# A change to a kernel

A Trainium2 kernel in raw Bass. Each change is traced through the code before it is run; then its result is given, and at the end why.

## The inputs

From the reference program:

~~~python
D_MODEL = 1024
BATCH = 1
SEQ = 512
DEPTH = 2
N_MIXERS = 2
N_GDN_LAYERS = (DEPTH + 1) // 2
N_DIFF_LAYERS = DEPTH // 2
GDN_HEADS = 8
GDN_DK = 128
GDN_DV = 128
GDN_QK = GDN_HEADS * GDN_DK
GDN_V = GDN_HEADS * GDN_DV
GDN_CONV = 4
GDN_CHUNK = 64
GDN_IN = 2 * GDN_QK + 2 * GDN_V + 2 * GDN_HEADS
DIFF_HEADS = 8
DIFF_HD = D_MODEL // (2 * DIFF_HEADS)
DIFF_IN = 3 * D_MODEL
DIFF_Q_BLOCK = 128
ROPE_THETA = 10000.0
FFN_HIDDEN = 2816
FFN_CONV = 3
DEEPNORM_ALPHA = (2.0 * DEPTH) ** 0.25
DEEPNORM_BETA = (8.0 * DEPTH) ** -0.25
LN_EPS = 1e-5
RMS_EPS = 1e-6
kernel_name = "hybrid_gdn_diffattn_convffn_deepnorm"
_drawn_inputs = setup_inputs
def setup_inputs(seed: int = 0) -> dict:
    key = jax.random.key(seed)
    ks = jax.random.split(key, 24)
    f32 = jnp.float32
    nrm = lambda k, shape, s: jax.random.normal(k, shape, f32) * s
    x = jax.random.normal(ks[0], (BATCH, SEQ, D_MODEL), f32)
    offset = jax.random.randint(ks[1], (BATCH, 1), 0, 4096, dtype=jnp.int32)
    positions = offset + jnp.arange(SEQ, dtype=jnp.int32)[None, :]
    ng, nd = N_GDN_LAYERS, N_DIFF_LAYERS
    conv_ch = 2 * GDN_QK + GDN_V
    dt = jnp.exp(jax.random.uniform(ks[2], (ng, GDN_HEADS), f32, math.log(1e-3), math.log(1e-1)))
    return {
        "x": x,
        "positions": positions,
        "gdn_w_in": nrm(ks[3], (ng, D_MODEL, GDN_IN), D_MODEL ** -0.5),
        "gdn_conv_w": nrm(ks[4], (ng, GDN_CONV, conv_ch), GDN_CONV ** -0.5),
        "gdn_a_log": jnp.log(jax.random.uniform(ks[5], (ng, GDN_HEADS), f32, 1.0, 16.0)),
        "gdn_dt_bias": dt + jnp.log(-jnp.expm1(-dt)),
        "gdn_norm_w": 1.0 + nrm(ks[6], (ng, GDN_DV), 0.02),
        "gdn_w_out": nrm(ks[7], (ng, GDN_V, D_MODEL), GDN_V ** -0.5 * DEEPNORM_BETA),
        "diff_w_in": nrm(ks[8], (nd, D_MODEL, DIFF_IN), D_MODEL ** -0.5),
        "diff_lam_q1": nrm(ks[9], (nd, DIFF_HD), 0.1),
        "diff_lam_k1": nrm(ks[10], (nd, DIFF_HD), 0.1),
        "diff_lam_q2": nrm(ks[11], (nd, DIFF_HD), 0.1),
        "diff_lam_k2": nrm(ks[12], (nd, DIFF_HD), 0.1),
        "diff_subln_w": 1.0 + nrm(ks[13], (nd, 2 * DIFF_HD), 0.02),
        "diff_w_out": nrm(ks[14], (nd, D_MODEL, D_MODEL), D_MODEL ** -0.5 * DEEPNORM_BETA),
        "ffn_w_up": nrm(ks[15], (DEPTH, D_MODEL, 2 * FFN_HIDDEN), D_MODEL ** -0.5),
        "ffn_conv_w": nrm(ks[16], (DEPTH, FFN_CONV, 2 * FFN_HIDDEN), FFN_CONV ** -0.5),
        "ffn_conv_b": nrm(ks[17], (DEPTH, 2 * FFN_HIDDEN), 0.01),
        "ffn_w_down": nrm(ks[18], (DEPTH, FFN_HIDDEN, D_MODEL), FFN_HIDDEN ** -0.5 * DEEPNORM_BETA),
        "ln_mix_g": 1.0 + nrm(ks[19], (DEPTH, D_MODEL), 0.02),
        "ln_mix_b": nrm(ks[20], (DEPTH, D_MODEL), 0.01),
        "ln_ffn_g": 1.0 + nrm(ks[21], (DEPTH, D_MODEL), 0.02),
        "ln_ffn_b": nrm(ks[22], (DEPTH, D_MODEL), 0.01),
    }
def setup_inputs(seed=0):
    import zlib
    import numpy as np
    out = dict(_drawn_inputs(seed))
    spreads = {}
    factors = {'gdn_norm_w': 24.165,
     'diff_lam_q1': 34.724,
     'diff_lam_k1': 50.096,
     'diff_lam_k2': 33.04,
     'diff_subln_w': 24.876,
     'ffn_conv_b': 8.0,
     'ln_mix_b': 3.1,
     'ln_ffn_b': 3.054,
     'diff_lam_q2': 8.0}
    for name, (base, spread) in spreads.items():
        noise = np.random.default_rng([zlib.crc32(name.encode()), seed]).standard_normal(out[name].shape)
        drawn = base * np.exp(spread * noise) if base else spread * noise
        out[name] = __import__('jax').numpy.asarray(drawn.astype(out[name].dtype))
    for name, factor in factors.items():
        out[name] = (out[name] * factor).astype(out[name].dtype)
    return out
~~~

## The kernel

This version passes the check below. Parts that the changes do not touch are left out, as marked.

~~~python
from contextlib import ExitStack
import itertools
import math
import numpy as np
import concourse.bass as bass
from concourse import mybir
F32 = mybir.dt.float32
F32R = mybir.dt.float32r
BF16 = mybir.dt.bfloat16
I32 = mybir.dt.int32
ALU = mybir.AluOpType
ACT = mybir.ActivationFunctionType
AX = mybir.AxisListType
ds = bass.ds
P = 128
T = 512
NT = T // P
D = 1024
KT = D // P
HEADS = 8
PAIRS = HEADS // 2
HD = 64
FFN = 2816
JT = FFN // P
DEPTH = 2
ALPHA = (2.0 * DEPTH) ** 0.25
LN_EPS = 1e-5
RMS_EPS = 1e-6
F32_MAX = float(np.finfo(np.float32).max)
ROOT_MAX = 1.8446e19
SMALL = 2.0 ** -8
LAM_INIT = 0.8 - 0.6 * math.exp(-0.3)
SLOT = 1024
RAW = 2
WS = 4
LEVELS = [2, 4, 8, 16, 32, 64]
GDN_AHEAD = HEADS - 1
ATT_AHEAD = HEADS - 2
ATT_FILL = [(1, 0, 0), (3, 0, 1), (6, 0, 2), (8, 0, 3), (10, 1, 0), (11, 1, 1), (12, 1, 2), (13, 1, 3), (14, 0, 4),
            (14, 1, 4), (15, 0, 5), (15, 1, 5)]
# ... lines 41 to 47 left out
C_GDN_OUT = C_GDN_IN + 4 * HEADS
C_UP = [C_GDN_OUT + HEADS, 0]
C_DOWN = [C_UP[0] + 2 * JT, 0]
C_V = C_DOWN[0] + JT
C_QK = C_V + KT
C_ATT_OUT = C_QK + 2 * HEADS
# ... lines 54 to 61 left out
def numbered(keys):
    return {k: i + 1 for i, k in enumerate(keys)}, len(keys)
LV = [f"{k}{s}" for s in LEVELS for k in ("P", "T", "TT") if (k, s) != ("T", LEVELS[-1])]
PE_AT, PE_N = numbered(["kk", "qk", "kt", "lt", "vt"] + LV
                       + ["v0", "w", "S0", "v1", "S1", "v2", "S2", "v3", "o", "ms"])
DVE_AT, DVE_N = numbered(["L", "T0a", "T0", "A", "Rw", "kd", "Rv"] + LV + ["S0", "S1", "S2", "o1", "og", "hi", "lo"])
ACT_AT, ACT_N = numbered(["DDr", "DTr", "DD", "DT", "er", "LT", "v0", "w", "v1", "v2", "v3", "sq", "ln", "rms"])
POOL_AT, POOL_N = numbered(["qd", "mA", "TTa", "TT"])
ORDER = (3, 0, 1, 2)
IA, IA_N = numbered(["q tap", "q silu", "q sq", "k tap", "k silu", "k sq", "q ln", "k ln", "v tap",
                     "q exp", "k exp", "v silu"])
ID, ID_N = numbered(["q1", "q2", "k1", "k2", "v1", "v2", "q norm", "k norm"])
# ... lines 74 to 83 left out
def build(nc, a):
    ctx = ExitStack()
    with ctx:
# ... lines 87 to 106 left out
        after = sb("after", [P, P])
# ... lines 108 to 110 left out
        mean_h = sb("mean_h", [P, P])
        swap = sb("swap", [P, P])
        ident_16 = sb("ident_16", [P, P], BF16)
        causal_16 = sb("causal_16", [P, P], BF16)
# ... lines 115 to 134 left out
        free_at = {"y": y_at, "uh0": uh_at, "ul0": ul_at, "uh": uh_at + HEADS * T * 4, "ul": ul_at + HEADS * T * 4}
        def place(region, slot, name, shape, dt=F32):
            return nc.alloc_sbuf_tensor_at(name, shape, dt, offset=free_at[region] + slot * slot_bytes)
        rows = place("uh", 0, "rows", [P, 5, P])
        w_ab = place("uh", 2, "w_ab", [P, KT, 2 * HEADS])
        wab_hi = place("uh0", 0, "wab_hi", [P, KT, P], F32R)
        wab_lo = place("uh0", 2, "wab_lo", [P, KT, P], F32R)
        abT = place("uh0", 4, "abT", [P, T])
        from_mid = place("uh0", 5, "from_mid", [P, P])
        gcol_t = place("uh0", 7, "gcol_t", [P, P])
        ang, turns = place("y", 4, "ang", [P, T]), place("y", 5, "turns", [P, T])
        pos_i = place("y", 6, "pos_i", [P, T], I32)
        lamp = place("y", 7, "lamp", [P, 2, HD])
        acc_a = place("y", 0, "acc_a", [P, 2, T])
        acc_b = place("y", 2, "acc_b", [P, 2, T])
        qT, kT, vT, gT = ([place("y", 4 * e + i, f"{n}T{e}", [P, T]) for e in BOTH] for i, n in enumerate("qkvg"))
        sq_q = place("uh", 13, "sq_q", [P, T])
        sq_k = place("ul", 13, "sq_k", [P, T])
        sq_qk = [sq_q, sq_k]
        def pair(name, slot, shape=(P, NT, P)):
            return [place("uh", slot, f"{name}0", list(shape)), place("ul", slot, f"{name}1", list(shape))]
        PB, ROW, KD, ER, DT, DD, LT, TM, TT, RW, RV, QD = (pair(n, i) for i, n in enumerate(
            ["PB", "ROW", "KD", "ER", "DT", "DD", "LT", "TM", "TT", "RW", "RV", "QD"]))
        WN, AT, LM = ROW, DT, DD
        S_V = pair("SV", 12, (P, 2, P))
        v_tok = place("y", 0, "v_tok", [P, NT, D])
# ... lines 161 to 167 stand in the diff
        Pm = [place("ul", 4 + i, f"Pm{i}", [P, T]) for i in range(2)]
        PTs = [place("ul", 6 + i, f"PTs{i}", [P, T]) for i in range(2)]
# ... lines 170 to 176 stand in the diff
            place("y", 2, "gdn_lo3", [P, SLOT], F32R)]
        att_hi = [place("y", 0, "att_hi0", [P, SLOT], F32R), place("y", 4, "att_hi1", [P, SLOT], F32R),
                  place("uh", 0, "att_hi2", [P, SLOT], F32R), place("uh", 4, "att_hi3", [P, SLOT], F32R)]
        att_lo = [place("y", 2, "att_lo0", [P, SLOT], F32R), place("y", 6, "att_lo1", [P, SLOT], F32R),
                  place("uh", 2, "att_lo2", [P, SLOT], F32R), place("uh", 11, "att_lo3", [P, SLOT], F32R)]
        def chunk_at(c):
            for base, hi, lo in ((C_GDN_OUT, gdn_hi, gdn_lo), (C_ATT_OUT, att_hi, att_lo)):
                if base + WS <= c < base + HEADS:
                    return hi[c - base - WS], lo[c - base - WS]
            return w_hi[:, c % WS, :], w_lo[:, c % WS, :]
        bank = [ctx.enter_context(nc.psum_tensor(f"bank{i}", [P, T], F32)) for i in range(8)]
# ... lines 188 to 203 left out
        lam_dve, lam_act = sem("lam_dve"), sem("lam_act")
# ... lines 205 to 210 left out
        t_pe, t_dve, t_act, v_head = sem("t_pe"), sem("t_dve"), sem("t_act"), sem("v_head")
        rot_pe, rope_pool, rope_head = sem("rot_pe"), sem("rope_pool"), sem("rope_head")
        n_sq, n_sum, n_std, n_dve = sem("n_sq"), sem("n_sum"), sem("n_std"), sem("n_dve")
# ... lines 214 to 217 left out
        def wait_done(eng, stage, tb, half):
            kind, count = DONE[stage, tb, half]
            eng.wait_ge(tb_done if kind == "half" else chunk_done, count)
# ... lines 221 to 227 left out
        att_nw = vec[:, 0, 89:90]
        neg_lam = small[:, 4:5]
        att_w = small[:, 5:6]
        bias_rms = eps[:, 0:1]
        bias_ln = eps[:, 1:2]
        bias_rms_small = eps[:, 2:3]
# ... lines 234 to 253 left out
        def hold_lo(dve, c):
            dve.wait_ge(hi_ready, c + 1)
            hi, lo = chunk_at(c)
# ... lines 257 to 266 left out
        def _(sp):
            def load(base, it, r, src, first=False):
# ... lines 269 to 271 left out
                dst = raw[:, (base + r) % RAW, 0:nk * nn].rearrange("p (k n) -> p k n", k=nk)
                sp.dma_start(dst, src).then_inc(raw_loaded[(base + r) % RAW], 16)
# ... lines 274 to 294 left out
            def param(dst, src, loaded=params_loaded):
                sp.dma_start(dst, src).then_inc(loaded, 16)
# ... lines 297 to 374 left out
        def _(pool):
# ... lines 376 to 421 left out
            pool.wait_ge(lam_dve, LAM_DVE)
            with pool.Fori(0, PAIRS) as it:
                for e in BOTH:
                    h = 2 * it + e
                    own = 1 + h * POOL_N
# ... lines 427 to 429 left out
                    pool.wait_ge(in_dve, 1 + ID_N * h + ID["q norm"])
                    nc.gpsimd.tensor_tensor(QD[e][:, :, :], qT[e][:, :].rearrange("p (n t) -> p n t", n=NT),
                                            ER[e][:, :, :], ALU.mult).then_inc(d_pool, 1)
                    pool.wait_ge(d_dve, D_DVE0 + h * DVE_N + DVE_AT["A"])
                    nc.gpsimd.tensor_tensor(AT[e][:, :, :], AT[e][:, :, :], rep(upto[:, :]),
                                            ALU.mult).then_inc(d_pool, 1)
                    pool.wait_ge(d_act, from_act + ACT_AT["LT"])
                    nc.gpsimd.tensor_tensor(TT[e][:, :, :], LT[e][:, :, :], rep(level1T[:, :]),
                                            ALU.mult).then_inc(d_pool, 1)
                    pool.wait_ge(d_pool, own + POOL_AT["TTa"])
                    nc.gpsimd.tensor_tensor(TT[e][:, :, :], TT[e][:, :, :], rep(ident[:, :]),
                                            ALU.add).then_inc(d_pool, 1)
            def affine(i):
                for tb in range(POOL_TB):
# ... lines 444 to 447 left out
                    nc.gpsimd.tensor_tensor(y, y, gb[:, 0, :], ALU.mult).then_inc(ln_pool, 1)
                    pool.wait_ge(ln_pool, LP_N * i + LP["g", tb])
                    nc.gpsimd.tensor_tensor(y, y, gb[:, 1, :], ALU.add).then_inc(ln_pool, 1)
            affine(0)
            affine(1)
# ... lines 453 to 459 stand in the diff
                nc.gpsimd.tensor_copy(vh[:, :, :], v_tok[:, :, ds(g * P, P)]).then_inc(v_head, 1)
            rope_cos(0, 0)
            rope_cos(0, 1)
            take_v(0)
            with pool.Fori(0, HEADS - 1) as h:
                for kind in range(2):
                    rope_cos(h + 1, kind)
                pool.wait_ge(t_pe, 1 + TP_N * h + TP["pv"])
# ... lines 468 to 471 left out
        def _(act):
            def hi(j, tb):
# ... lines 474 to 478 left out
            hi(0, 0)
            hi(0, 1)
            split_hi(act, 0, 0, 0)
            hi(0, 2)
            hi(0, 3)
# ... lines 484 to 501 left out
            nc.scalar.activation(z, z, ACT.Exp, scale=-1.0).then_inc(ab_act, 1)
            nc.scalar.activation(ab[:, 1, :, HEADS:], b_in, ACT.Exp, scale=-1.0).then_inc(ab_act, 1)
            act.wait_ge(ab_act, 1)
            nc.scalar.activation(z, z, ACT.Ln, bias=ones[:, 0:1]).then_inc(ab_act, 1)
            nc.scalar.activation(heads_row[:, 0, :], heads_row[:, 0, :], ACT.Exp).then_inc(ab_act, 1)
            act.wait_ge(ab_dve, 5)
            nc.scalar.activation(b_in, ab[:, 1, :, HEADS:], ACT.Ln).then_inc(ab_act, 1)
            act.wait_ge(ab_psum, 6)
            nc.scalar.activation(bege[:, :, :], bank[2][:, 64:96].rearrange("p (n h) -> p n h", n=NT),
                                 ACT.Exp).then_inc(ab_act, 1)
            nc.scalar.activation(kdecs[:, :, :], bank[2][:, 96:128].rearrange("p (n h) -> p n h", n=NT),
                                 ACT.Exp).then_inc(ab_act, 1)
            act.wait_ge(lam_dve, 2)
            nc.scalar.activation(small[:, 2:4], small[:, 0:2], ACT.Exp).then_inc(lam_act, 1)
            def tap(h, r):
                act.wait_ge(chunk_done, 4 * h + r + 1)
                act.wait_ge(in_act, 1 + IA_N * h + (IA["q silu"] if r == 3 else 0))
                nc.scalar.activation(scr[:, r % 2, :], bank[r % 2][:, :], ACT.Copy,
                                     scale=gcw(3, (r - 1) * 8 + h)).then_inc(in_act, 1)
            def silu(h, e, r):
                dst = (qT, kT, vT)[r - 1][e]
                wait_read(act, r, 2 * h + r // 2)
                nc.scalar.activation(dst[:, :], scr[:, r % 2, :], ACT.Silu).then_inc(in_act, 1)
                if r < 3:
                    act.wait_ge(in_act, 1 + IA_N * h + IA["qk"[r - 1] + " silu"])
                    nc.scalar.activation(sq_qk[r - 1][:, :], dst[:, :], ACT.Square).then_inc(in_act, 1)
            def norm_ln(h, e, i):
                act.wait_ge(in_sums, 2 * h + i + 1)
                nc.scalar.activation(sq_qk[i][:, :], X(e, i)[:, :], ACT.Ln, bias=bias_rms).then_inc(in_act, 1)
            def norm_exp(h, i):
                act.wait_ge(in_act, 1 + IA_N * h + IA["qk"[i] + " ln"])
                nc.scalar.activation(sq_qk[i][:, :], sq_qk[i][:, :], ACT.Exp, scale=-0.5).then_inc(in_act, 1)
            def step(h, e, more):
# ... lines 535 to 540 left out
                for dst, col, sign, key in ((DD, neg_col, 1.0, "DDr"), (DT, gcol, -1.0, "DTr")):
                    for n in range(NT):
                        ins = nc.scalar.activation(dst[e][:, n, :], ROW[e][:, n, :], ACT.Relu,
                                                   bias=col[:, n, ds(h, 1)], scale=sign)
                    ins.then_inc(d_act, 1)
                for dst, key in ((DD, "DDr"), (DT, "DTr")):
                    act.wait_ge(d_act, 1 + h * ACT_N + ACT_AT[key])
                    nc.scalar.activation(dst[e][:, :, :], dst[e][:, :, :], ACT.Exp, scale=-1.0).then_inc(d_act, 1)
# ... lines 549 to 569 left out
                nc.scalar.activation(WN[e][:, :, :], v3(X(e, 0)), ACT.Copy, scale=-1.0).then_inc(d_act, 1)
# ... lines 571 to 585 left out
                nc.scalar.activation(rms, X(e, 0)[:, :], ACT.Ln, bias=bias_rms).then_inc(d_act, 1)
# ... lines 587 to 590 left out
                nc.scalar.activation(rms, rms, ACT.Exp, scale=-0.5).then_inc(d_act, 1)
# ... lines 592 to 611 left out
            def deviation(i, tb):
                act.wait_ge(ln_dve, LN_N * i + LN["mv", tb])
                nc.scalar.activation(std[:, tb:tb + 1], mv[:, tb, 1:2], ACT.Sqrt, bias=bias_ln).then_inc(ln_act, 1)
# ... lines 615 to 656 left out
            def ffn(l):
                def tiles(it):
                    for r in range(4):
# ... lines 660 to 667 left out
                        nc.scalar.activation(acc, b[:, :], ACT.Identity, bias=fcb(l, t),
                                             scale=fcw(l, 2, t)).then_inc(f_act, 1)
# ... lines 670 to 689 left out
            def take(g, kind):
                act.wait_ge(chunk_done, C_QK + 2 * g + kind + 1)
                if not (isinstance(g, int) and g == 0):
                    act.wait_ge(rope_pool, 2 * g + kind - 1)
                nc.scalar.activation(qk_raw[kind][:, :], bank[kind][:, :], ACT.Copy,
                                     scale=(HD ** -0.5 if kind == 0 else 1.0)).then_inc(bank_read[kind], 1)
            def step(it, r):
                h = 2 * it + r
                more = not (isinstance(h, int) and h == HEADS - 1)
                def exps(qb):
                    W = (qb + 1) * P
                    for c in range(2):
                        act.wait_ge(t_dve, 1 + h * TD_N + TD["max", qb, c])
                        nc.scalar.activation(Eb[qb % 2][c][:, 0:W], bank[4 + 2 * (qb % 2) + c][:, 0:W], ACT.Exp,
                                             bias=att_col[:, qb % 2, 0, c:c + 1],
                                             accum_out=att_col[:, qb % 2, 1, c:c + 1]).then_inc(t_act, 1)
                def turned_p(qb):
# ... lines 707 to 712 stand in the diff
                if not more:
                    split_hi(act, C_QK, it, 2 * r + 4)
                turned_p(0)
                if not more:
                    split_hi(act, C_QK, it, 2 * r + 5)
                exps(2)
                turned_p(1)
                if not more:
# ... lines 721 to 723 left out
                if more:
# ... lines 725 to 728 left out
                turned_p(3)
                if not more:
                    hold_hi(act, C_ATT_OUT + 6, (rope_head, R_DVE0 + RD_N * h + RD["kr"]))
                    hold_hi(act, C_ATT_OUT + 7, (rope_head, R_DVE0 + RD_N * h + RD["kr"]))
                act.wait_ge(n_dve, ND_N * h + ND["oc"])
# ... lines 734 to 742 stand in the diff
            step(0, 0)
            with act.Fori(0, PAIRS - 1) as it:
                for r in (1, 2):
                    step(it, r)
            step(0, HEADS - 1)
# ... lines 748 to 751 left out
        def _(dve):
            nc.vector.memset(eps[:, 0:1], RMS_EPS)
            nc.vector.memset(eps[:, 2:3], RMS_EPS * SMALL * SMALL)
            nc.vector.memset(small[:, :], 0.0)
            for i, s in enumerate([*bank_read, in_act, in_dve, d_pe, d_dve, d_act, d_pool, f_act, f_dve,
                                   t_pe, t_dve, t_act, rope_head]):
                start = D_DVE0 if s is d_dve else R_DVE0 if s is rope_head else 1
                nc.vector.memset(scr[:, 0, i:i + 1], 0.0).then_inc(s, start)
            nc.vector.memset(eps[:, 1:2], LN_EPS).then_inc(eps_ready, 1)
            def lo(j, tb):
# ... lines 762 to 765 left out
            lo(0, 0)
            lo(0, 1)
            split_lo(dve, 0, 0, 0)
            lo(0, 2)
            lo(0, 3)
# ... lines 771 to 777 left out
            nc.vector.tensor_scalar(ang[:, :], ang[:, :], inv_f[:, 0:1], None, ALU.mult).then_inc(rope_dve, 1)
            def table(t, shift, k):
                dve.wait_ge(rope_dve, k)
                nc.vector.tensor_scalar(turns[:, :], ang[:, :], 1.0 / TWO_PI, shift, ALU.mult, ALU.add).then_inc(rope_dve, 1)
                dve.wait_ge(rope_dve, k + 1)
                nc.vector.tensor_scalar(turns[:, :], turns[:, :], ROUND, ROUND, ALU.add, ALU.subtract).then_inc(rope_dve, 1)
                src = ang
                for i, part in enumerate(two_pi_parts()):
                    dve.wait_ge(rope_dve, k + 2 + i)
                    nc.vector.scalar_tensor_tensor(t[:, :], turns[:, :], -part, src[:, :], ALU.mult,
                                                   ALU.add).then_inc(rope_dve, 1)
                    src = t
                dve.wait_ge(rope_dve, k + 6)
                nc.vector.tensor_scalar(t[:, :], t[:, :], shift * TWO_PI, 3.1415925, ALU.add, ALU.min).then_inc(rope_dve, 1)
# ... lines 792 to 806 left out
            nc.vector.tensor_tensor(a_in, a_in, row, ALU.add).then_inc(ab_dve, 1)
            dve.wait_ge(ab_dve, 2)
            nc.vector.scalar_tensor_tensor(z, a_in, -1.0, a_in, ALU.mult, ALU.max).then_inc(ab_dve, 1)
            nc.vector.tensor_scalar(a_in, a_in, 0.0, None, ALU.max).then_inc(ab_dve, 1)
            dve.wait_ge(ab_act, 2)
            nc.vector.tensor_scalar(ab[:, 1, :, HEADS:], ab[:, 1, :, HEADS:], 1.0, F32_MAX, ALU.add,
                                    ALU.min).then_inc(ab_dve, 1)
            dve.wait_ge(ab_dve, 5)
            nc.vector.reciprocal(beta[:, :, :], ab[:, 1, :, HEADS:]).then_inc(ab_dve, 1)
            dve.wait_ge(ab_act, 4)
            nc.vector.tensor_tensor(a_in, a_in, z, ALU.add).then_inc(ab_dve, 1)
            dve.wait_ge(ab_dve, 7)
            nc.vector.scalar_tensor_tensor(gdec[:, :, :], a_in, -1.0,
                                           heads_row[:, 0, :].unsqueeze(1).to_broadcast([P, NT, HEADS]),
                                           ALU.mult, ALU.mult).then_inc(ab_dve, 1)
# ... lines 822 to 827 left out
            nc.vector.tensor_tensor(bege[:, :, :], bege[:, :, :], beta[:, :, :], ALU.mult).then_inc(ab_dve, 1)
            for i in range(2):
                ins = nc.vector.tensor_tensor(lamp[:, i, :], lamv[:, 2 * i, :], lamv[:, 2 * i + 1, :], ALU.mult)
            ins.then_inc(lam_dve, 1)
            dve.wait_ge(lam_dve, 1)
            nc.vector.tensor_reduce(small[:, 0:2], lamp[:, :, :], AX.X, ALU.add).then_inc(lam_dve, 1)
            dve.wait_ge(lam_act, 1)
            nc.vector.tensor_tensor(small[:, 6:7], small[:, 3:4], small[:, 2:3], ALU.subtract).then_inc(lam_dve, 1)
# ... lines 836 to 842 stand in the diff
                if j == 0:
                    dve.wait_ge(in_act, 1 + IA_N * h + IA[name + " tap"])
                else:
                    dve.wait_ge(in_dve, 1 + ID_N * h + ID[f"{name}{j}"])
                ins = nc.vector.scalar_tensor_tensor(acc[:, sh:T], bank[r % 2][:, 0:T - sh], gcw(3 - sh, i * 8 + h),
                                                     acc[:, sh:T], ALU.mult, ALU.add)
                ins.then_inc(in_dve if j < 2 else bank_read[r % 2], 1)
            def norms(h, e):
                for i, name in enumerate("qk"):
                    dve.wait_ge(in_act, 1 + IA_N * h + IA[name + " exp"])
                    x = (qT, kT)[i][e]
                    nc.vector.scalar_tensor_tensor(x[:, :], sq_qk[i][:, :], P ** -0.5 if i == 0 else 1.0, x[:, :],
                                                   ALU.mult, ALU.mult).then_inc(in_dve, 1)
            def step(h, e, more):
                def pe(name):
                    dve.wait_ge(d_pe, 1 + h * PE_N + PE_AT[name])
                def own(name):
                    dve.wait_ge(d_dve, D_DVE0 + h * DVE_N + DVE_AT[name])
# ... lines 861 to 868 left out
                def masked(i):
                    pe(f"P{LEVELS[i]}")
                    nc.vector.tensor_tensor(PB[e][:, :, :], v3(X(e, 0)), rep(level[:, i + 1, :]),
                                            ALU.mult).then_inc(d_dve, 1)
                def added(i):
                    s = LEVELS[i]
                    if i < len(LEVELS) - 1:
                        pe(f"T{s}")
                        old = halves(TM[e][:, :, :].rearrange("p n t -> p (n t)"), s, 0)
                        nc.vector.tensor_tensor(old, halves(X(e, 1)[:, :], s, 0), old, ALU.add).then_inc(d_dve, 1)
                    pe(f"TT{s}")
                    old = halves(TT[e][:, :, :].rearrange("p n t -> p (n t)"), s, 1)
                    nc.vector.tensor_tensor(old, halves(X(e, 2)[:, :], s, 1), old, ALU.add).then_inc(d_dve, 1)
                pe("kk")
                act("DD")
                nc.vector.tensor_tensor(LM[e][:, :, :], v3(X(e, 0)), DD[e][:, :, :], ALU.mult).then_inc(d_dve, 1)
                own("L")
                nc.vector.tensor_tensor(TM[e][:, :, :], LM[e][:, :, :], rep(level[:, 0, :]), ALU.mult).then_inc(d_dve, 1)
                own("T0a")
                nc.vector.tensor_tensor(TM[e][:, :, :], TM[e][:, :, :], rep(ident[:, :]), ALU.add).then_inc(d_dve, 1)
                pe("qk")
                act("DT")
                nc.vector.tensor_tensor(AT[e][:, :, :], v3(X(e, 1)), DT[e][:, :, :], ALU.mult).then_inc(d_dve, 1)
                pe("kt")
                nc.vector.tensor_tensor(RW[e][:, :, :], v3(X(e, 2)), bc(bege), ALU.mult).then_inc(d_dve, 1)
                nc.vector.tensor_tensor(KD[e][:, :, :], v3(X(e, 2)), bc(kdecs), ALU.mult).then_inc(d_dve, 1)
                pe("vt")
                nc.vector.tensor_tensor(RV[e][:, :, :], v3(X(e, 1)), bc(beta), ALU.mult).then_inc(d_dve, 1)
# ... lines 897 to 932 left out
                for n in range(NT - 1):
# ... lines 934 to 937 left out
                    else:
                        own(f"S{n - 1}")
                        nc.vector.scalar_tensor_tensor(S, S, ER[e][:, n, P - 1:P], new, ALU.mult,
                                                       ALU.add).then_inc(d_dve, 1)
# ... lines 942 to 949 left out
                nc.vector.tensor_tensor(TM[e][:, :, :], v3(X(e, 2)), LT[e][:, :, :], ALU.mult).then_inc(d_dve, 1)
                own("o1")
                nc.vector.scalar_tensor_tensor(out, out, gdn_nw, gT[e][:, :], ALU.mult, ALU.mult).then_inc(d_dve, 1)
# ... lines 953 to 972 left out
            def stats(i, tb):
                def own(*key):
                    dve.wait_ge(ln_dve, LN_N * i + LN[key if len(key) > 1 else key[0]])
                for half in range(2):
# ... lines 977 to 979 left out
                    nc.vector.scalar_tensor_tensor(z, z, ALPHA, psum, ALU.mult,
                                                   ALU.add).then_inc(ln_dve, 1)
# ... lines 982 to 987 left out
            def scaled(i, tb):
                y, mean, rstd = x_tok[:, tb, :], mv[:, tb, 0:1], std[:, tb:tb + 1]
                if tb >= POOL_TB:
                    if tb == POOL_TB:
                        dve.wait_ge(gb_loaded, 32 * (i + 1))
                    nc.vector.scalar_tensor_tensor(y, y, mean, gb[:, 0, :], ALU.subtract, ALU.mult).then_inc(ln_dve, 1)
                dve.wait_ge(ln_act, NT * i + tb + 1)
                nc.vector.reciprocal(rstd, rstd).then_inc(ln_dve, 1)
                dve.wait_ge(ln_dve, LN_N * i + LN["inv", tb])
                if tb < POOL_TB:
                    nc.vector.tensor_scalar(y, y, mean, rstd, ALU.subtract, ALU.mult).then_inc(ln_dve, 1)
                    return
                for half in range(2):
                    c = slice(half * T, (half + 1) * T)
                    nc.vector.scalar_tensor_tensor(y[:, c], y[:, c], rstd, gb[:, 1, c], ALU.mult,
                                                   ALU.add).then_inc(ln_dve, 1)
# ... lines 1004 to 1023 left out
            def down(l):
# ... lines 1025 to 1043 left out
                if l == 0:
                    lo(j, 2)
                    lo(j, 3)
            def ffn(l):
                def tiles(it):
                    for r in range(4):
                        b = bank[UP_BANKS[l][r]] if isinstance(it, int) else bank[r % 2]
                        s, gate = r // 2, r % 2 == 0
                        p = JT * l + 2 * it + s
                        if not isinstance(it, int) or r >= 2:
# ... lines 1054 to 1058 left out
                        nc.vector.scalar_tensor_tensor(acc[:, 1:T], b[:, 0:T - 1], fcw(l, 1, t),
                                                       acc[:, 1:T], ALU.mult, ALU.add).then_inc(f_dve, 1)
                        dve.wait_ge(f_dve, 1 + n0 + 1)
                        nc.vector.scalar_tensor_tensor(acc[:, 2:T], b[:, 0:T - 2], fcw(l, 0, t),
                                                       acc[:, 2:T], ALU.mult,
                                                       ALU.add).then_inc(bank_read[r % 2], 1)
                        if not gate:
                            wait_read(dve, 1, T_UP[l] // 2 + 2 * it + s)
                            nc.vector.tensor_tensor(acc, acc_a[:, s, :], acc, ALU.mult).then_inc(f_dve, 1)
# ... lines 1068 to 1071 left out
                                                    ALU.subtract).then_inc(f_dve, 1)
                tiles(0)
                with dve.Fori(1, JT // 2) as it:
                    tiles(it)
            mixer_out(0)
            ffn(0)
# ... lines 1078 to 1085 stand in the diff
                last = R_DVE0 + RD_N * g
                dve.wait_ge(rot_pe, 2 * g + kind + 1)
# ... lines 1088 to 1112 stand in the diff
                n_own(h, "o")
                nc.vector.tensor_copy(u, att_o[:, :]).then_inc(n_dve, 1)
                n_own(h, "hi")
                nc.vector.tensor_tensor(u_lo[:, slot, :].rearrange("p a t -> p (a t)"), att_o[:, :], u.bitcast(F32),
                                        ALU.subtract).then_inc(n_dve, 1)
            def step(it, r):
                h = 2 * it + r
                first = isinstance(h, int) and h == 0
                more = not (isinstance(h, int) and h == HEADS - 1)
                def own(*key):
                    dve.wait_ge(t_dve, 1 + h * TD_N + TD[key])
                def maxima(qb):
                    for c in range(2):
                        dve.wait_ge(t_pe, 1 + h * TP_N + TP["sc", qb, c])
                        nc.vector.tensor_reduce(att_col[:, qb % 2, 0, c:c + 1],
                                                bank[4 + 2 * (qb % 2) + c][:, 0:(qb + 1) * P], AX.X,
                                                ALU.max, negate=True).then_inc(t_dve, 1)
# ... lines 1130 to 1159 stand in the diff
                    hold_lo(dve, C_ATT_OUT + 4)
                mix(3)
# ... lines 1162 to 1191 stand in the diff
            mixer_out(1)
            ffn(1)
            down(1)
        @block.tensor
        def _(pe):
# ... lines 1197 to 1213 left out
            def unit(i, tb, k, c, K, hi, lo, held, done):
                pe.wait_ge(lo_ready, c + 1)
                tok, (high, low) = slice(tb * P, (tb + 1) * P), chunk_at(c)
                for half in range(2):
                    out, cols = bank[OUT_BANKS[i][tb][half]][:, :], slice(half * T, (half + 1) * T)
                    nc.tensor.matmul(out, hi[:, k, tok], high[:, cols], start=(k == 0), stop=False)
                    nc.tensor.matmul(out, hi[:, k, tok], low[:, cols], start=False, stop=False)
                    ins = nc.tensor.matmul(out, lo[:, k, tok], high[:, cols], start=False, stop=(k == K - 1))
# ... lines 1222 to 1225 left out
            def block_products(b, s, k, last, cols=slice(0, T)):
                hi, lo = (w[:, s, k * P:(k + 1) * P] for w in (w_hi, w_lo))
                out = bank[b][:, cols]
                nc.tensor.matmul(out, hi, x_hi[:, k, cols], start=(k == 0), stop=False)
# ... lines 1230 to 1245 left out
            def step(h, e, more):
# ... lines 1247 to 1252 left out
                def fill(p0, p1):
                    if more:
                        project(h + 1, p0, p1)
                    else:
                        for q in range(p0 * 2 * GDN_AHEAD // (4 * KT), p1 * 2 * GDN_AHEAD // (4 * KT)):
                            if q == 0:
                                pe.wait_ge(bank_read[0], T_UP[0] // 2 + 1)
                                pe.wait_ge(bank_read[1], T_UP[0] // 2 + 1)
                            if q == 1:
                                pe.wait_ge(d_act, 1 + (HEADS - 1) * ACT_N)
                                pe.wait_ge(d_dve, D_DVE0 + (HEADS - 1) * DVE_N)
                            if q == 2 * GDN_AHEAD - 2:
                                pe.wait_ge(d_dve, D_DVE0 + h * DVE_N)
                            mixer_unit(0, q % 2, q // 2)
# ... lines 1267 to 1286 left out
                pe.wait_ge(in_dve, 1 + ID_N * h + ID["k norm"])
# ... lines 1288 to 1474 left out
            def project_qk(g, odd, p0, p1):
                for p in range(p0, p1):
                    kind, k = p // KT, p % KT
                    if k == 0:
                        pe.wait_ge(lo_ready, C_QK + 2 * g + kind + 1)
                        pe.wait_ge(bank_read[kind], T_QK // 2 + g + 1)
                    block_products(kind, (C_QK + 2 * odd + kind) % WS, k, k == KT - 1)
            def rotate(g, kind):
# ... lines 1483 to 1488 stand in the diff
                def dve(*key):
                    pe.wait_ge(t_dve, 1 + h * TD_N + TD[key])
                def act(*key):
                    pe.wait_ge(t_act, 1 + h * TA_N + TA[key])
                def fill(p0, p1):
                    if last:
                        for q in range(len(ATT_FILL)):
                            if p0 <= ATT_FILL[q][0] < p1:
                                if q == 0:
                                    pe.wait_ge(bank_read[0], T_UP[1] // 2 + 1)
                                    pe.wait_ge(bank_read[1], T_UP[1] // 2 + 1)
                                if ATT_FILL[q][1:] == (1, 0):
                                    act("exp", 2, 1)
                                mixer_unit(1, *ATT_FILL[q][1:])
                    else:
                        project_qk(h + 1, (r + 1) % 2, p0, p1)
                def scores(qb):
                    W = (qb + 1) * P
# ... lines 1507 to 1516 stand in the diff
                        act("PT", qb - 1)
                    for kb_ in range(qb + 1):
                        c = slice(kb_ * P, (kb_ + 1) * P)
                        ins = nc.tensor.transpose(bank[2][:, c], Pm[qb % 2][:, c], ident[:, :])
                    ins.then_inc(t_pe, 1)
                def values(qb):
                    act("PT", qb)
                    for kb_ in range(qb + 1):
                        ins = nc.tensor.matmul(bank[3][:, qb * P:(qb + 1) * P], vh[:, kb_, :],
                                               PTs[qb % 2][:, kb_ * P:(kb_ + 1) * P], start=(kb_ == 0),
# ... lines 1527 to 1542 stand in the diff
                fill(8, 10)
                turn(2)
                fill(10, 11)
                values(2)
                fill(11, 13)
# ... lines 1548 to 1571 stand in the diff
            for k in (HEADS - 2, HEADS - 1):
                pe.wait_ge(n_dve, ND_N * (k + 1))
                for tb in range(3):
                    mixer_unit(1, tb, k)
            mixer_rest(1)
            ffn_start(1)
            ffn(1)
            down(1)
TA, TA_N = numbered([("exp", 0, 0), ("exp", 0, 1), ("exp", 1, 0), ("exp", 1, 1), ("PT", 0), ("exp", 2, 0), ("exp", 2, 1),
# ... lines 1581 to 1591 stand in the diff
N_PARAMS = DEPTH * 4 + 2 + 4 + 2 + 4
N_MASKS = 2 + 1 + 2 + 2 + 4 + 1 + 1 + 3 * 7 + 2 + 2 + 2 + 3
AB_DVE = 12
def finished():
    last = [C_GDN_OUT + HEADS - 1, C_DOWN[0] + JT - 1, C_V + KT - 1, C_ATT_OUT + HEADS - 1, C_DOWN[1] + JT - 1]
    at, n = {}, 0
    for stage, tb, half in itertools.product(range(5), range(NT), range(2)):
        if half == 1 and tb == NT - 1:
            at[stage, tb, half] = "chunk", last[stage] + 1
# ... lines 1601 to 1604 left out
DONE = finished()
ST_OUT, ST_V = [0, 1, 3, 4], 2
LN, LN_N = numbered([(key, tb, *rest) for tb in range(NT) for key, *rest in
                     [("z", 0), ("z", 1), ("bn", 0), ("bn", 1), ("mv",)]
                     + ([("inv",), ("n",)] if tb < POOL_TB else [("c",), ("inv",), ("y", 0), ("y", 1)])])
LP, LP_N = numbered([(key, tb) for tb in range(POOL_TB) for key in ("g", "b")])
# ... lines 1611 to 1615 left out
def kernel(**inputs):
# ... lines 1617 to 1622 left out
    aps = {n: nc.dram_tensor(f"in_{n}", v.shape, mybir.dt.from_np(v.dtype), kind="ExternalInput").ap()
           for n, v in arrays.items()}
    aps["out"] = nc.dram_tensor("out_x", (1, T, D), F32, kind="ExternalOutput").ap()
# ... lines 1626 to 1628 left out
~~~

## The check

Each version is built for the chip and then run in the instruction-level simulator with its race detector on. The run must end, and the outputs must be finite and agree with the reference within bounds. A version can fail by a data race, a semaphore race, a deadlock, NaN or inf, wrong values, a read of memory that it has not written, or a refusal by the build. The simulator fills memory that was never written with NaN and refuses most reads of bytes that still belong to an earlier tile. The race detector takes semaphore waits and drains, with what follows from them, as order. Queue order serves between TensorE's matmuls and transposes, except in the row-tile case below; on another engine it does not order a compute instruction's write after an earlier compute instruction's read, whatever the distance. It also counts as data races, when nothing orders them, two engines on one PSUM bank and 32-partition quadrant, reads included; two matmuls from different row tiles of one tiling mode into one bank and quadrant; and two Pool instructions in which different Q7 cores both read or both write the same 16 partitions, the cores being counted from each operand's start partition. A wait on an engine's compute instruction covers its earlier compute instructions. Most reads of SBUF or PSUM bytes last written under another tensor's name are refused, padding included.

## Change 1, to the kernel above

~~~diff
--- before.py
+++ after.py
@@ -161,7 +161,7 @@
         qk_raw = [place("uh", i, f"qk_raw{i}", [P, T]) for i in range(2)]
         rope1 = [place("uh", 2 + i, f"rope1{i}", [P, T]) for i in range(2)]
         rope2 = [place("uh", 4 + i, f"rope2{i}", [P, T]) for i in range(2)]
-        qz = [place("uh", 6 + i, f"qz{i}", [P, T]) for i in range(2)]
+        qr = place("uh", 6, "qr", [P, T])
         kr = place("uh", 8, "kr", [P, T])
         vh = place("uh", 9, "vh", [P, NT, P])
         Eb = [[place("ul", 2 * i + c, f"Eb{i}{c}", [P, T]) for c in range(2)] for i in range(2)]
@@ -170,7 +170,6 @@
         att_sq = place("ul", 8, "att_sq", [P, T])
         att_std = place("ul", 9, "att_std", [P, T])
         att_o = place("ul", 10, "att_o", [P, T])
-        att_flag = place("uh", 10, "att_flag", [P, T])
         att_col = place("ul", 11, "att_col", [P, 2, 3, 2])
         gdn_hi = [place("uh", 4 * i, f"gdn_hi{i}", [P, SLOT], F32R) for i in range(3)] + [place("y", 0, "gdn_hi3", [P, SLOT], F32R)]
         gdn_lo = [place("uh", 4 * i + 2, f"gdn_lo{i}", [P, SLOT], F32R) for i in range(3)] + [
@@ -453,7 +452,7 @@
             pool.wait_ge(v_out, 2 * NT)
             def rope_cos(g, kind):
                 wait_read(pool, kind, T_QK // 2 + g)
-                pool.wait_ge(rope_head, R_DVE0 - RD_N + RD_N * g + (RD["qz 1"] if kind == 0 else RD["kr"]))
+                pool.wait_ge(rope_head, R_DVE0 - RD_N + RD_N * g + (RD["qr"] if kind == 0 else RD["kr"]))
                 nc.gpsimd.tensor_tensor(rope1[kind][:, :], qk_raw[kind][:, :], cos[:, :],
                                         ALU.mult).then_inc(rope_pool, 1)
             def take_v(g):
@@ -707,6 +706,14 @@
                     W = (qb + 1) * P
                     act.wait_ge(t_pe, 1 + h * TP_N + TP["turn", qb])
                     nc.scalar.activation(PTs[qb % 2][:, 0:W], bank[2][:, 0:W], ACT.Copy).then_inc(t_act, 1)
+                def norm(g):
+                    act.wait_ge(n_sum, g + 1)
+                    nc.scalar.activation(att_std[:, :], bank[2][:, :], ACT.Ln, bias=bias_rms_small,
+                                         scale=SMALL * SMALL).then_inc(n_std, 1)
+                    act.wait_ge(n_std, 2 * g + 1)
+                    nc.scalar.activation(att_std[:, :], att_std[:, :], ACT.Exp, scale=-0.5).then_inc(n_std, 1)
+                if not (isinstance(h, int) and h == 0):
+                    norm(h - 1)
                 exps(0)
                 exps(1)
                 split_hi(act, C_QK, it, 2 * r + 3)
@@ -734,9 +741,9 @@
                 nc.scalar.activation(att_sq[:, :], att_o[:, :], ACT.Square).then_inc(n_sq, 1)
                 if more:
                     take(h + 1, 1)
-                act.wait_ge(n_sum, h + 1)
-                nc.scalar.activation(att_std[:, :], bank[2][:, :], ACT.Sqrt, bias=bias_rms_small,
-                                     scale=SMALL * SMALL).then_inc(n_std, 1)
+                if not more:
+                    norm(h)
+            nc.scalar.preload_act_table_set("natural_log_exp_and_others")
             take(0, 0)
             split_hi(act, C_QK, 0, 2)
             take(0, 1)
@@ -836,7 +843,7 @@
             dve.wait_ge(lam_dve, 3)
             nc.vector.tensor_scalar(neg_lam, small[:, 6:7], -LAM_INIT, None, ALU.add).then_inc(lam_dve, 1)
             dve.wait_ge(vec_ready, 5)
-            nc.vector.tensor_scalar(att_w, att_nw, 1.0 - LAM_INIT, None, ALU.mult).then_inc(lam_dve, 1)
+            nc.vector.tensor_scalar(att_w, att_nw, (1.0 - LAM_INIT) * SMALL, None, ALU.mult).then_inc(lam_dve, 1)
             def tap(h, r, j):
                 i, acc, sh = r - 1, scr[:, r % 2, :], j + 1
                 name = "qkv"[i]
@@ -1078,8 +1085,6 @@
             down(0)
             for k in range(4, KT + 2):
                 split_lo(dve, C_V, 0, k)
-            for c in range(2):
-                nc.vector.memset(qz[c][P // 2 * (1 - c):P // 2 * (2 - c), :], 0.0)
             split_lo(dve, C_QK, 0, 2)
             def rope(g, kind):
                 name = "qk"[kind]
@@ -1088,25 +1093,18 @@
                 nc.vector.tensor_tensor(rope2[kind][:, :], bank[4 + kind][:, :], sin[:, :], ALU.mult).then_inc(rope_head, 1)
                 dve.wait_ge(rope_head, last + RD["rope2 " + name])
                 dve.wait_ge(rope_pool, 2 * g + kind + 1)
-                if kind == 0:
-                    for c in range(2):
-                        half = slice(P // 2 * c, P // 2 * (c + 1))
-                        nc.vector.tensor_tensor(qz[c][half, :], rope1[0][half, :], rope2[0][half, :],
-                                                ALU.add).then_inc(rope_head, 1)
-                else:
-                    nc.vector.tensor_tensor(kr[:, :], rope1[1][:, :], rope2[1][:, :], ALU.add).then_inc(rope_head, 1)
+                dst = (qr, kr)[kind]
+                nc.vector.tensor_tensor(dst[:, :], rope1[kind][:, :], rope2[kind][:, :], ALU.add).then_inc(rope_head, 1)
             def n_own(h, name):
                 dve.wait_ge(n_dve, ND_N * h + ND[name])
-            def inverse(h, half):
-                c = slice(half * T // 2, (half + 1) * T // 2)
-                dve.wait_ge(n_std, h + 1)
-                nc.vector.reciprocal(att_std[:, c], att_std[:, c]).then_inc(n_dve, 1)
+            def guarded(h):
+                dve.wait_ge(n_std, 2 * h + 2)
+                nc.vector.scalar_tensor_tensor(att_std[:, :], bank[2][:, :], F32_MAX / P, att_std[:, :], ALU.is_le,
+                                               ALU.mult).then_inc(n_dve, 1)
             def weighted(h):
-                n_own(h, "inv 1")
-                nc.vector.scalar_tensor_tensor(att_std[:, :], att_std[:, :], att_w, att_flag[:, :], ALU.mult,
+                n_own(h, "rw")
+                nc.vector.scalar_tensor_tensor(att_o[:, :], att_o[:, :], att_w, att_std[:, :], ALU.mult,
                                                ALU.mult).then_inc(n_dve, 1)
-                n_own(h, "rw")
-                nc.vector.tensor_tensor(att_o[:, :], att_o[:, :], att_std[:, :], ALU.mult).then_inc(n_dve, 1)
             def split_out(h):
                 slot = ds(h, 1)
                 u = u_hi[:, slot, :].rearrange("p a t -> p (a t)")
@@ -1130,30 +1128,30 @@
                 def mix(qb):
                     W, col = (qb + 1) * P, att_col[:, qb % 2]
                     dve.wait_ge(t_act, 1 + h * TA_N + TA["exp", qb, 1])
+                    e0, e1 = (Eb[qb % 2][c][:, 0:W] for c in range(2))
                     nc.vector.reciprocal(col[:, 2, :], col[:, 1, :]).then_inc(t_dve, 1)
                     own("rec", qb)
-                    nc.vector.tensor_tensor(col[:, 1, 1:2], col[:, 2, 1:2], neg_lam, ALU.mult).then_inc(t_dve, 1)
-                    nc.vector.tensor_scalar(Eb[qb % 2][0][:, 0:W], Eb[qb % 2][0][:, 0:W], col[:, 2, 0:1], None,
-                                            ALU.mult).then_inc(t_dve, 1)
-                    own("e0", qb)
-                    nc.vector.scalar_tensor_tensor(Pm[qb % 2][:, 0:W], Eb[qb % 2][1][:, 0:W], col[:, 1, 1:2],
-                                                   Eb[qb % 2][0][:, 0:W], ALU.mult, ALU.add).then_inc(t_dve, 1)
+                    nc.vector.tensor_scalar(e1, e1, col[:, 2, 1:2], neg_lam, ALU.mult, ALU.mult).then_inc(t_dve, 1)
+                    own("e1", qb)
+                    nc.vector.scalar_tensor_tensor(Pm[qb % 2][:, 0:W], e0, col[:, 2, 0:1], e1, ALU.mult,
+                                                   ALU.add).then_inc(t_dve, 1)
+                rope(h, 1)
                 maxima(0)
                 maxima(1)
+                if not first:
+                    guarded(h - 1)
                 mix(0)
                 split_lo(dve, C_QK, it, 2 * r + 3)
                 if not more:
                     split_lo(dve, C_QK, it, 2 * r + 4)
+                mix(1)
                 maxima(2)
-                mix(1)
                 if not more:
                     split_lo(dve, C_QK, it, 2 * r + 5)
                 if not first:
-                    inverse(h - 1, 0)
+                    weighted(h - 1)
                 maxima(3)
                 mix(2)
-                if not first:
-                    inverse(h - 1, 1)
                 if more:
                     split_lo(dve, C_QK, it, 2 * r + 4)
                 else:
@@ -1162,30 +1160,22 @@
                 if not more:
                     hold_lo(dve, C_ATT_OUT + 5)
                 if not first:
-                    weighted(h - 1)
                     split_out(h - 1)
-                if not first:
                     n_own(h - 1, "lo")
+                if more:
+                    rope(h + 1, 0)
                 dve.wait_ge(t_pe, 1 + h * TP_N + TP["pv"])
                 nc.vector.tensor_scalar(att_o[:, :], bank[3][:, :], ROOT_MAX, -ROOT_MAX, ALU.min,
                                         ALU.max).then_inc(n_dve, 1)
-                if more:
-                    rope(h + 1, 0)
-                    rope(h + 1, 1)
                 if not more:
                     hold_lo(dve, C_ATT_OUT + 6)
-                dve.wait_ge(n_std, h + 1)
-                nc.vector.tensor_scalar(att_flag[:, :], bank[2][:, :], F32_MAX / P, SMALL, ALU.is_le,
-                                        ALU.mult).then_inc(n_dve, 1)
             rope(0, 0)
-            rope(0, 1)
             step(0, 0)
             with dve.Fori(0, PAIRS - 1) as it:
                 for r in (1, 2):
                     step(it, r)
             step(0, HEADS - 1)
-            inverse(HEADS - 1, 0)
-            inverse(HEADS - 1, 1)
+            guarded(HEADS - 1)
             weighted(HEADS - 1)
             split_out(HEADS - 1)
             hold_lo(dve, C_ATT_OUT + 7)
@@ -1483,6 +1473,9 @@
                 wait_read(pe, kind, T_QK // 2 + g)
                 nc.tensor.matmul(bank[4 + kind][:, :], swap[:, :], qk_raw[kind][:, :], start=True,
                                  stop=True).then_inc(rot_pe, 1)
+            def mean_square(h):
+                pe.wait_ge(n_sq, h + 1)
+                nc.tensor.matmul(bank[2][:, :], mean_h[:, :], att_sq[:, :], start=True, stop=True).then_inc(n_sum, 1)
             def step(it, r):
                 h = 2 * it + r
                 last = isinstance(h, int) and h == HEADS - 1
@@ -1507,10 +1500,12 @@
                     if qb >= 2:
                         act("exp", qb - 2, 1)
                     for c in range(2):
-                        b = bank[4 + 2 * (qb % 2) + c]
-                        nc.tensor.matmul(b[:, 0:W], qz[c][:, qb * P:W], kr[:, 0:W], start=True, stop=False)
-                        nc.tensor.matmul(b[:, qb * P:W], ident_16[:, :], causal_16[:, :], start=False,
-                                         stop=True).then_inc(t_pe, 1)
+                        half = slice(P // 2 * c, P // 2 * (c + 1))
+                        nc.tensor.matmul(bank[4 + 2 * (qb % 2) + c][:, 0:W], qr[half, qb * P:W], kr[half, 0:W],
+                                         start=True, stop=False)
+                    for c in range(2):
+                        nc.tensor.matmul(bank[4 + 2 * (qb % 2) + c][:, qb * P:W], ident_16[:, :], causal_16[:, :],
+                                         start=False, stop=True).then_inc(t_pe, 1)
                 def turn(qb):
                     dve("Pm", qb)
                     if qb > 0:
@@ -1527,16 +1522,20 @@
                                                stop=(kb_ == qb))
                     if qb == NT - 1:
                         ins.then_inc(t_pe, 1)
-                fill(0, 3)
+                fill(0, 1)
+                if not (isinstance(h, int) and h == 0):
+                    mean_square(h - 1)
+                rotate(h, 1)
+                fill(1, 3)
                 pe.wait_ge(rope_head, R_DVE0 + RD_N * h + RD["kr"])
                 scores(0)
                 scores(1)
-                fill(3, 5)
+                fill(3, 6)
                 turn(0)
                 scores(2)
                 pe.wait_ge(v_head, h + 1)
                 values(0)
-                fill(5, 8)
+                fill(6, 8)
                 turn(1)
                 scores(3)
                 values(1)
@@ -1548,24 +1547,20 @@
                 if not last:
                     rotate(h + 1, 0)
                 turn(3)
-                fill(13, 14)
+                fill(13, 15)
                 values(3)
-                fill(14, 16)
+                fill(15, 16)
                 act("PT", NT - 1)
-                pe.wait_ge(n_sq, h + 1)
-                nc.tensor.matmul(bank[2][:, :], mean_h[:, :], att_sq[:, :], start=True, stop=True).then_inc(n_sum, 1)
-                if not last:
-                    rotate(h + 1, 1)
             pe.wait_ge(v_out, 2)
             project_qk(0, 0, 0, 2 * KT)
             pe.wait_ge(v_out, 2 * NT)
             rotate(0, 0)
-            rotate(0, 1)
             step(0, 0)
             with pe.Fori(0, PAIRS - 1) as it:
                 for r in (1, 2):
                     step(it, r)
             step(0, HEADS - 1)
+            mean_square(HEADS - 1)
             pe.wait_ge(t_act, 1 + (HEADS - 1) * TA_N + TA["exp", 3, 1])
             for k in range(ATT_AHEAD):
                 mixer_unit(1, 2, k)
@@ -1581,11 +1576,11 @@
                      ("PT", 1), ("exp", 3, 0), ("exp", 3, 1), ("PT", 2), ("PT", 3)])
 TD, TD_N = numbered([("max", 0, 0), ("max", 0, 1)]
                     + [k for qb in range(NT) for k in ((("max", qb + 1, 0), ("max", qb + 1, 1)) if qb + 1 < NT else ())
-                       + (("rec", qb), ("nl", qb), ("e0", qb), ("Pm", qb))])
+                       + (("rec", qb), ("e1", qb), ("Pm", qb))])
 TP, TP_N = numbered([("sc", 0, 0), ("sc", 0, 1), ("sc", 1, 0), ("sc", 1, 1), ("turn", 0), ("sc", 2, 0), ("sc", 2, 1),
                      ("turn", 1), ("sc", 3, 0), ("sc", 3, 1), ("turn", 2), ("turn", 3), "pv"])
-RD, RD_N = numbered(["rope2 q", "qz 0", "qz 1", "rope2 k", "kr"])
-ND, ND_N = numbered(["oc", "flag", "inv 0", "inv 1", "rw", "o", "hi", "lo"])
+RD, RD_N = numbered(["rope2 q", "qr", "rope2 k", "kr"])
+ND, ND_N = numbered(["oc", "rw", "o", "hi", "lo"])
 D_DVE0 = 1 + DVE_N
 R_DVE0 = 1 + RD_N
 VEC_ROWS = [90, 88, 88, 88, 96]
~~~

### Trace

1. Hunks in order.
 - `qz` pair becomes `qr` (uh 6); `att_flag` (uh 10) goes.
 - Pool's `rope_cos` waits on `RD["qr"]`.
 - ACT: `norm(g)`, Ln then Exp from bank 2 into `att_std`, moves to the start of the next step; a table preload is added.
 - `att_w` takes the factor SMALL.
 - DVE: the `qz` memsets go, `rope` writes `qr` or `kr`, `guarded` replaces `inverse` and the flag, and `weighted` is one op.
 - `mix` has three ops; `rope(h, 1)` opens the step; `mix(1)` and `maxima(2)` are reordered; `rope(h + 1, 0)` precedes the `pv` wait.
 - PE: `mean_square(h - 1)` and `rotate(h, 1)` move into the step; scores use 64-row halves; fills shift.
 - Tables: TD has "e1" in place of "nl" and "e0"; RD_N = 4, ND_N = 5.

2. Rope counts. R_DVE0 = 5. The order is q(0), k(0), q(1), k(1), each adding two, and `last = R_DVE0 + RD_N * g` agrees. For g=0 Pool waits for 1+2=3, already met. For g=1 it waits for 5+2=7, which is qr(0), so rope1[0] is free. `rot_pe` runs 1 (q0), 2 (k0), 3 (q1), matching `2 * g + kind + 1`.

3. Can `qr` be overwritten while scores(3) reads it? `rope(h + 1, 0)` follows `mix(3)`, which waits for exp(3,1). `maxima(3)` on the same DVE has also waited for sc(3,1), on the last of the PE's score matmuls. Both cover the reads. `kr` is rewritten only in the next step.

4. Score operands. `qr[half, qb*P:W]` and `kr[half, 0:W]` start together at partition 0 or 64, K=64, M=128. c=0 goes to bank 4 (or 6) and c=1 to bank 5 (or 7), so the two row tiles never share a bank. The PSUM page of the Trainium skill makes only different row tiles of one tiling mode in one bank × quadrant collide. The causal matmul that adds into each bank uses the full array, another mode, and comes later in the queue. The product equals that of the zero-padded `qz`.

5. Bank 2. `mean_square(h-1)` follows `act("PT", NT - 1)` of the previous step. Its readers are Ln on ACT, then `guarded` on DVE after n_std 2h, so they do not meet. turn(0) rewrites bank 2 only after Pm(0), and `guarded(h - 1)` stands before `mix(0)` on DVE. That closes the bank.

6. `att_std` and `att_o`. norm(h-1) writes `att_std` after ACT waited for oc(h-1), which DVE issues after weighted(h-2). Weighted overwrites `att_o` after Square through n_sq, n_sum and n_std. n_dve runs oc, rw, o, hi, lo, oc(1)=6, matching ND. `guarded` has one PSUM input, which is legal. exp(-0.5 ln x) with SMALL moved into `att_w` is the same value; an overflowed mean gives 0 times 0.

7. `mix` operands. `tensor_scalar(e1, e1, rec1, neg_lam)` takes two fp32 pointer scalars. It increments t_dve three times per call: rec, e1, Pm. Algebra: e0·rec0 + e1·rec1·neg_lam, as before.

8. Does the issue order on DVE agree with TD? The list evaluates to:
 - max0 = 1,2; max1 = 3,4; rec0 = 5, e1(0) = 6, Pm0 = 7;
 - max2 = 8,9; rec1 = 10, e1(1) = 11, Pm1 = 12;
 - max3 = 13,14; mix2 = 15 to 17; mix3 = 18 to 20. TD_N = 20.

 The removed order was `mix(0)`, `maxima(2)`, `mix(1)`, which is that list. The new order is `mix(0)`, `mix(1)`, `maxima(2)`, while the comprehension still puts ("max", qb + 1) before the mix keys of qb.

9. First trip, h = 0, t_dve starting at 1. maxima(0) and maxima(1) bring it to 5; mix(0) brings it to 8, and its own waits (1+5, 1+6) are met on the way. mix(1) waits for exp(1,1), which ACT gives after max1. Its reciprocal increments to 9. Then `own("rec", 1)` waits for 1 + 0 + 10 = 11. The two missing increments belong to `maxima(2)`, which now stands behind this wait on the same in-order queue. Every printed t_dve increment is a DVE one and the DVE step is printed around this point, so the value stays at 9. DVE is stuck in step(0,0). A middle trip or the last would have the same gap of two, but is never reached.

10. The other engines. PE does turn(0), scores(2), values(0), then turn(1) waits for Pm1 = 13 and stops. ACT passes turned_p(0). exp(2,0) waits for 1+8 = 9, which rec1 has met in place of max(2,0). It therefore reads bank 4 with no order after scores(2), and a stale maximum. exp(2,1) waits for 10 and stops. So a data race on bank 4 also arises beside the hang; whether it is reported before the stop depends on when the detector speaks.

11. Remaining places. `fill` covers 0 to 16 without a gap: 0-1, 1-3, 3-6, 6-8, 8-10, 10-11, 11-13, 13-15, 15-16. The k=4 units now before values(3) need `hold_lo(+4)`, which stands before mix(3). `hold_hi(+6)` and `hold_hi(+7)` wait for kr(7), which covers qk_raw and rope2. The conditions of hold_hi +4 and +5 are in left-out lines. The preload names the set that the ScalarE page gives for exp together with ln.

12. Weighing. The reworked norm, rope and score parts close. The swap of `mix(1)` and `maxima(2)` without a matching TD makes DVE wait for its own later increments, on every schedule, in the first attention step. The bank 4 race of step 10 has the same cause and is the nearest rival. The forecast is that the run cannot end: a deadlock, with a reported data race as the second possibility.

Verdict before the run: it deadlocks (chance of passing: 2 in 100).

### Result

The version failed with a data race.

~~~text
PsumBankConflict: PSUM bank conflict (core 0): Activation READ(bank4) and the earlier PE WRITE(bank4) both use PSUM bank 4, partitions 0-31, and nothing orders them: the earlier instruction is PE instruction #3966 and engine Activation is only synchronized with PE instructions through #3963.
Prior Instruction I-7410 :  PE Matmult out=[dt.float32@bank4_set+256:[[512, 128], [1, 128]]] in=[dt.bfloat16@causal_16_set:[[128, 128], [1, 128]], dt.bfloat16@ident_16_set:[[128, 128], [1, 128]]] start_tensor_calc=False stop_tensor_calc=True tile_size=(128, 128) tile_position=(0, 0)  update:S[t_pe]++1
Current Instruction I-1810 : ACT Activation wait:S[t_dve]>=9 out=[dt.float32@Eb00_108_set:[[512, 128], [1, 384]], dt.float32@att_col_119_set+2:[[12, 128], [1, 1]]] in=[dt.float32@bank4_set:[[512, 128], [1, 384]], dt.float32@att_col_119_set:[[12, 128], [1, 1]], 1, 0] func=ActivationFunctionType.Exp  update:S[t_act]++1
~~~

## Trying a fix

Step 10 found this race, from the mismatch of step 8. The message's `S[t_dve]>=9` is `exp(2,0)`, which `rec1` satisfies; it reads bank4 while PE instruction #3966, the causal matmul of `scores(2)`, is unordered. TD must list both early mixes before `("max", 2, 0)`.

~~~diff
--- before.py
+++ after.py
@@ -1575,7 +1575,7 @@
 TA, TA_N = numbered([("exp", 0, 0), ("exp", 0, 1), ("exp", 1, 0), ("exp", 1, 1), ("PT", 0), ("exp", 2, 0), ("exp", 2, 1),
                      ("PT", 1), ("exp", 3, 0), ("exp", 3, 1), ("PT", 2), ("PT", 3)])
-TD, TD_N = numbered([("max", 0, 0), ("max", 0, 1)]
-                    + [k for qb in range(NT) for k in ((("max", qb + 1, 0), ("max", qb + 1, 1)) if qb + 1 < NT else ())
-                       + (("rec", qb), ("e1", qb), ("Pm", qb))])
+TD, TD_N = numbered([k for q0 in (0, 2) for k in
+                     [("max", qb, c) for qb in (q0, q0 + 1) for c in range(2)]
+                     + [(key, qb) for qb in (q0, q0 + 1) for key in ("rec", "e1", "Pm")]])
 TP, TP_N = numbered([("sc", 0, 0), ("sc", 0, 1), ("sc", 1, 0), ("sc", 1, 1), ("turn", 0), ("sc", 2, 0), ("sc", 2, 1),
                      ("turn", 1), ("sc", 3, 0), ("sc", 3, 1), ("turn", 2), ("turn", 3), "pv"])
~~~

TD becomes max0, max1, mix0, mix1, max2, max3, mix2, mix3, still 20 counts. `own("rec", 1)` then waits for 9, which its own reciprocal supplies, and `exp(2,0)` waits for 12, after max2 has waited for `scores(2)`. Both mixes need only exps of blocks 0 and 1, so no cycle appears. The remaining risk is a hidden fault later in the step, in the moved rotates, half-height scores or left-out holds; the printed chains close. Chance of passing: 85 in 100.

The patched version stopped with an error in the simulator.

~~~text
AssertionError: Valid range for Ln on the Scalar Engine is [-1.8446744073709552e19, 1.8446744073709552e19], got 5.1918778e33
~~~

### A second try, on top of the first

The run shows the first fault gone and another that it hid. The message is a range error for Ln, with no instruction named. `att_o` is clamped to `ROOT_MAX`, 1.8446e19, so its mean square in bank 2 reaches about 3.4026e38. The new `norm` passes it through `ACT.Ln` with `scale=SMALL * SMALL`, 2^-16, and 3.4026e38 / 65536 is about 5.192e33, the value printed; the limit is 2^64. The replaced `ACT.Sqrt` took this scale, and `guarded` zeroes such columns only after the Ln. Even an unflagged mean, up to `F32_MAX / P` or 2^121, would exceed the limit. The repair must bring 2^128 below 2^64 without clipping useful means. `SMALL` is the one place: it sets the scale, `bias_rms_small` and the compensating factor in `att_w` together. 2^-33 gives a largest input of about 4.6e18.

~~~diff
--- before.py
+++ after.py
@@ -29,5 +29,5 @@
 F32_MAX = float(np.finfo(np.float32).max)
 ROOT_MAX = 1.8446e19
-SMALL = 2.0 ** -8
+SMALL = 2.0 ** -33
 LAM_INIT = 0.8 - 0.6 * math.exp(-0.3)
 SLOT = 1024
~~~

The largest Ln input becomes 3.4026e38 times 2^-66, a quarter of the limit. The epsilon becomes about 1.4e-26, a normal fp32, Exp stays below about 1e13, and `att_w` cancels the factor exactly as a power of two. The logarithm is rounded at magnitudes up to about 60, a relative error near 1e-6. Risks are the output bounds, a left-out use of `SMALL`, and a later ordering fault not yet reached. Chance of passing: 84 in 100.

The patched version passed the check.

The run confirms that with the recounted TD and `SMALL = 2.0 ** -33` no race, hang or range error is left; it was not run on a chip. Both faults are cured, and the reordered mixes and the Ln and Exp form stay. The first cause's "TD must list both early mixes" is too strong: restoring `maxima(2)` before `mix(1)` would also match, at the price of that part. The accuracy near 1e-6 in the forecast was not measured on its own. That no use of `SMALL` in left-out lines suffers rests on this run, not on printed lines.

## Why change 1 failed

Two rules decide the case. A wait on a counting semaphore names a producer only while the number table lists the increments in the order in which the code issues them. That comes from `numbered` and from the first message. Before the change, `maxima(2)` stood before `mix(1)` on the in-order DVE, as TD lists them, so ACT's wait stood for a reduction that had itself waited for the scores.

A chip would be harmed too. The PSUM page of the Trainium skill gives `PSUM_COLLISION` and wrong read data for engines that meet in one bank and quadrant.

The second rule comes from the second message: an input of the function must lie in its valid range on every column, also on those whose result a later flag zeroes. Replacing one function by another of equal value does not carry the range over. Before the change the scale belonged to Sqrt, which ran in the passing kernel with the mean times 2^-16. A power of two shared by scale, epsilon and weight cancels in exact arithmetic and can be moved while the function's input stays in its valid range and these and their products that matter stay normal numbers; through Ln and Exp it still changes the rounding.

The trace in hindsight. Steps 8 to 10 reach the first cause and both consequences, with right numbers. Step 12 weighed them wrongly: it called the bank 4 race "the nearest rival", and step 10 left open "whether it is reported before the stop depends on when the detector speaks". The increment that releases the early Exp is issued just before the wait on which DVE stops, and `scores(2)` needs only `turn(0)` and `exp(0,1)`, both reachable. Both accesses therefore execute before everything has stopped, and a hang is known only after that. The self-wait follows from the code, but no run reached it.

Step 12's "The reworked norm, rope and score parts close" missed the second fault. Step 6 compared the values, "the same value", and followed an overflowed mean to 0 times 0, but did not ask what range Ln accepts for a clamped output. The "0 times 0" is also wrong: the clamp keeps the mean finite, as the second message shows, so Exp would give about 1.4e-17 and only the flag is 0.

Step 4's "only" is wider than the PSUM page, which also makes two different engines in one bank and quadrant collide.

To carry over. When instructions that increment one counting semaphore are reordered, recount the number table in issue order and check each waiter on every engine. If a wrong early release and a self-wait follow from the same miscount, see whether both the released access and the one it should have followed can run before the stall; if so the race is met first. When one function replaces another of equal value, take the largest and smallest inputs through its scale and bias and compare them with the range of the new function.
